# Hand-off of the first weight chunk's hi/lo split between ScalarE and VectorE at kernel start

A Trainium2 kernel in raw Bass, reviewed for correctness before it was run.

## The reference

~~~python
import math
import jax, jax.numpy as jnp
from jax import lax
import numpy as np
D_MODEL = 2048
BATCH = 1
SEQ = 256
DEPTH = 2
N_A = DEPTH // 2
N_B = DEPTH - N_A
DA_HEADS = 8
DA_HEAD_DIM = 128
DA_ROT = DA_HEAD_DIM // 4
DA_QKV = 3 * DA_HEADS * 2 * DA_HEAD_DIM
MLA_HEADS = 16
Q_LORA = 384
KV_LORA = 512
QK_NOPE = 128
QK_ROPE = 64
V_DIM = 128
D_FF = 4 * D_MODEL
ROPE_THETA = 500000.0
Q_BLOCK = 128
NORM_EPS = 1e-6
SUBLN_EPS = 1e-5
kernel_name = "yoco_diffattn_mla_hybrid"
def rms_norm(x, g, eps=NORM_EPS):
    xf = x.astype(jnp.float32)
    y = xf * lax.rsqrt(jnp.mean(xf * xf, axis=-1, keepdims=True) + eps)
    return (y * g.astype(jnp.float32)).astype(x.dtype)
def rope_cos_sin(positions, rot_dim, dtype):
    inv = ROPE_THETA ** (-jnp.arange(0, rot_dim, 2, dtype=jnp.float32) / rot_dim)
    ang = positions.astype(jnp.float32)[..., None] * inv
    return jnp.cos(ang).astype(dtype), jnp.sin(ang).astype(dtype)
def apply_rope(x, cos, sin):
    x1, x2 = jnp.split(x, 2, axis=-1)
    return jnp.concatenate([x1 * cos - x2 * sin, x2 * cos + x1 * sin], axis=-1)
def partial_rope(x, cos, sin, rot):
    return jnp.concatenate([apply_rope(x[..., :rot], cos, sin), x[..., rot:]], axis=-1)
def to_blocks(t):
    B, S = t.shape[:2]
    return jnp.moveaxis(t.reshape((B, S // Q_BLOCK, Q_BLOCK) + t.shape[2:]), 1, 0)
def from_blocks(t):
    t = jnp.moveaxis(t, 0, 1)
    return t.reshape((t.shape[0], t.shape[1] * t.shape[2]) + t.shape[3:])
def causal_softmax(s, blk_idx, seq):
    q_pos = blk_idx * Q_BLOCK + jnp.arange(Q_BLOCK)
    mask = jnp.arange(seq)[None, :] <= q_pos[:, None]
    return jax.nn.softmax(jnp.where(mask, s, -jnp.inf), axis=-1)
def diff_attention_core(q1, q2, k1, k2, v, lam):
    S = q1.shape[1]
    scale = DA_HEAD_DIM ** -0.5
    def block(args):
        qa, qb, i = args
        s1 = jnp.einsum('bqhd,bkhd->bhqk', qa, k1, preferred_element_type=jnp.float32) * scale
        s2 = jnp.einsum('bqhd,bkhd->bhqk', qb, k2, preferred_element_type=jnp.float32) * scale
        a = causal_softmax(s1, i, S) - lam * causal_softmax(s2, i, S)
        return jnp.einsum('bhqk,bkhe->bqhe', a.astype(v.dtype), v)
    out = lax.map(block, (to_blocks(q1), to_blocks(q2), jnp.arange(S // Q_BLOCK)))
    return from_blocks(out)
def diff_attention(h, w_qkv, lam_vecs, subln_g, w_o, cos, sin, layer_idx):
    B, S, _ = h.shape
    n_qk = DA_HEADS * 2 * DA_HEAD_DIM
    q, k, v = jnp.split(h @ w_qkv, [n_qk, 2 * n_qk], axis=-1)
    c, s_ = cos[:, :, None, :], sin[:, :, None, :]
    q = partial_rope(q.reshape(B, S, 2 * DA_HEADS, DA_HEAD_DIM), c, s_, DA_ROT)
    k = partial_rope(k.reshape(B, S, 2 * DA_HEADS, DA_HEAD_DIM), c, s_, DA_ROT)
    q = q.reshape(B, S, DA_HEADS, 2, DA_HEAD_DIM)
    k = k.reshape(B, S, DA_HEADS, 2, DA_HEAD_DIM)
    v = v.reshape(B, S, DA_HEADS, 2 * DA_HEAD_DIM)
    lam_init = 0.8 - 0.6 * math.exp(-0.3 * layer_idx)
    lv = lam_vecs.astype(jnp.float32)
    lam = jnp.exp(jnp.sum(lv[0] * lv[1])) - jnp.exp(jnp.sum(lv[2] * lv[3])) + lam_init
    o = diff_attention_core(q[..., 0, :], q[..., 1, :], k[..., 0, :], k[..., 1, :], v, lam)
    o = rms_norm(o, subln_g, eps=SUBLN_EPS) * (1.0 - lam_init)
    return o.reshape(B, S, DA_HEADS * 2 * DA_HEAD_DIM) @ w_o
def shared_latent_kv(x, kv_in_norm_g, w_dkv, kv_norm_g, w_ukv, cos, sin):
    B, S, _ = x.shape
    kv_a = rms_norm(x, kv_in_norm_g) @ w_dkv
    c_kv = rms_norm(kv_a[..., :KV_LORA], kv_norm_g)
    k_rope = apply_rope(kv_a[..., KV_LORA:], cos, sin)
    kv = (c_kv @ w_ukv).reshape(B, S, MLA_HEADS, QK_NOPE + V_DIM)
    return kv[..., :QK_NOPE], k_rope, kv[..., QK_NOPE:]
def mla_core(q_nope, q_rope, k_nope, k_rope, v):
    S = q_nope.shape[1]
    scale = (QK_NOPE + QK_ROPE) ** -0.5
    def block(args):
        qn, qr, i = args
        s = (jnp.einsum('bqhd,bkhd->bhqk', qn, k_nope, preferred_element_type=jnp.float32)
             + jnp.einsum('bqhr,bkr->bhqk', qr, k_rope, preferred_element_type=jnp.float32)) * scale
        p = causal_softmax(s, i, S)
        return jnp.einsum('bhqk,bkhd->bqhd', p.astype(v.dtype), v)
    out = lax.map(block, (to_blocks(q_nope), to_blocks(q_rope), jnp.arange(S // Q_BLOCK)))
    return from_blocks(out)
def mla_attention(h, w_dq, q_norm_g, w_uq, w_o, k_nope, k_rope, v, cos, sin):
    B, S, _ = h.shape
    cq = rms_norm(h @ w_dq, q_norm_g)
    q = (cq @ w_uq).reshape(B, S, MLA_HEADS, QK_NOPE + QK_ROPE)
    q_rope = apply_rope(q[..., QK_NOPE:], cos[:, :, None, :], sin[:, :, None, :])
    o = mla_core(q[..., :QK_NOPE], q_rope, k_nope, k_rope, v)
    return o.reshape(B, S, MLA_HEADS * V_DIM) @ w_o
def sq_relu_mlp(h, w_up, w_down):
    return jnp.square(jax.nn.relu(h @ w_up)) @ w_down
def setup_inputs(seed: int = 0) -> dict:
    key = jax.random.key(seed)
    ks = jax.random.split(key, 24)
    f32 = jnp.float32
    def w(k, shape, fan_in):
        return jax.random.normal(k, shape, f32) * (fan_in ** -0.5)
    def gain(k, shape):
        return 1.0 + 0.02 * jax.random.normal(k, shape, f32)
    return {
        "x": jax.random.normal(ks[0], (BATCH, SEQ, D_MODEL), f32),
        "positions": jnp.broadcast_to(jnp.arange(SEQ, dtype=jnp.int32), (BATCH, SEQ)),
        "a_norm_g": gain(ks[1], (N_A, D_MODEL)),
        "a_w_qkv": w(ks[2], (N_A, D_MODEL, DA_QKV), D_MODEL),
        "a_lambda": 0.1 * jax.random.normal(ks[3], (N_A, 4, DA_HEAD_DIM), f32),
        "a_subln_g": gain(ks[4], (N_A, 2 * DA_HEAD_DIM)),
        "a_w_o": w(ks[5], (N_A, DA_HEADS * 2 * DA_HEAD_DIM, D_MODEL), DA_HEADS * 2 * DA_HEAD_DIM),
        "kv_in_norm_g": gain(ks[6], (D_MODEL,)),
        "w_dkv": w(ks[7], (D_MODEL, KV_LORA + QK_ROPE), D_MODEL),
        "kv_norm_g": gain(ks[8], (KV_LORA,)),
        "w_ukv": w(ks[9], (KV_LORA, MLA_HEADS * (QK_NOPE + V_DIM)), KV_LORA),
        "b_norm_g": gain(ks[10], (N_B, D_MODEL)),
        "b_w_dq": w(ks[11], (N_B, D_MODEL, Q_LORA), D_MODEL),
        "b_q_norm_g": gain(ks[12], (N_B, Q_LORA)),
        "b_w_uq": w(ks[13], (N_B, Q_LORA, MLA_HEADS * (QK_NOPE + QK_ROPE)), Q_LORA),
        "b_w_o": w(ks[14], (N_B, MLA_HEADS * V_DIM, D_MODEL), MLA_HEADS * V_DIM),
        "mlp_norm_g": gain(ks[15], (DEPTH, D_MODEL)),
        "w_up": w(ks[16], (DEPTH, D_MODEL, D_FF), D_MODEL),
        "w_down": w(ks[17], (DEPTH, D_FF, D_MODEL), D_FF),
        "final_norm_g": gain(ks[18], (D_MODEL,)),
    }
def reference(x, positions, a_norm_g, a_w_qkv, a_lambda, a_subln_g, a_w_o,
              kv_in_norm_g, w_dkv, kv_norm_g, w_ukv,
              b_norm_g, b_w_dq, b_q_norm_g, b_w_uq, b_w_o,
              mlp_norm_g, w_up, w_down, final_norm_g):
    cos_a, sin_a = rope_cos_sin(positions, DA_ROT, x.dtype)
    cos_b, sin_b = rope_cos_sin(positions, QK_ROPE, x.dtype)
    k_nope = k_rope = v = None
    for l in range(DEPTH):
        if l < N_A:
            x = x + diff_attention(rms_norm(x, a_norm_g[l]), a_w_qkv[l], a_lambda[l],
                                   a_subln_g[l], a_w_o[l], cos_a, sin_a, l)
        else:
            j = l - N_A
            if j == 0:
                k_nope, k_rope, v = shared_latent_kv(x, kv_in_norm_g, w_dkv, kv_norm_g,
                                                     w_ukv, cos_b, sin_b)
            x = x + mla_attention(rms_norm(x, b_norm_g[j]), b_w_dq[j], b_q_norm_g[j],
                                  b_w_uq[j], b_w_o[j], k_nope, k_rope, v, cos_b, sin_b)
        x = x + sq_relu_mlp(rms_norm(x, mlp_norm_g[l]), w_up[l], w_down[l])
    return rms_norm(x, final_norm_g)
_drawn_inputs = setup_inputs
def setup_inputs(seed=0):
    import zlib
    import numpy as np
    out = dict(_drawn_inputs(seed))
    spreads = {}
    factors = {'a_subln_g': 4.101,
     'kv_in_norm_g': 8.0,
     'kv_norm_g': 8.0,
     'b_norm_g': 8.0,
     'b_q_norm_g': 8.0,
     'mlp_norm_g': 2.714,
     'final_norm_g': 2.868}
    for name, (base, spread) in spreads.items():
        noise = np.random.default_rng([zlib.crc32(name.encode()), seed]).standard_normal(out[name].shape)
        drawn = base * np.exp(spread * noise) if base else spread * noise
        out[name] = __import__('jax').numpy.asarray(drawn.astype(out[name].dtype))
    for name, factor in factors.items():
        out[name] = (out[name] * factor).astype(out[name].dtype)
    return out
~~~

## The kernel before

This version passed the check below.

Parts that the change does not touch are left out, as marked.

~~~python
from contextlib import ExitStack
import concourse.bass as bass
import numpy as np
from concourse import mybir
F32 = mybir.dt.float32
F32R = mybir.dt.float32r
I32 = mybir.dt.int32
ALU = mybir.AluOpType
ACT = mybir.ActivationFunctionType
AX = mybir.AxisListType
P = 128
SEQ, D = 256, 2048
TT = SEQ // P
KC = D // P
NB = 512
DFF = 4 * D
DA_HEADS, DA_DIM, DA_ROT = 8, 128, 32
MLA_HEADS, Q_LORA, KV_LORA, NOPE, ROPE, VDIM = 16, 384, 512, 128, 64, 128
THETA = 500000.0
EPS, SUB_EPS = 1e-6, 1e-5
LAM_INIT = 0.2
DA_SCALE = float(DA_DIM) ** -0.5
MLA_SCALE = float(NOPE + ROPE) ** -0.5
MASKED = -3.0e38
KEYS = P + 2 * P
DA_PAIRS = DA_HEADS // 2
QUARTERS = DFF // D
JB = D // NB
MLA_PAIRS = MLA_HEADS // 2
MLA_GROUPS = MLA_HEADS // 4
MLA_CHUNKS = (4, 3, 3, 4)
B_QKV = 0
B_WO = B_QKV + 3 * DA_PAIRS
B_MLP = [B_WO + JB, 0]
B_DKV = B_MLP[0] + 2 * JB * QUARTERS
B_RQ = B_DKV + 1
B_MLA = B_RQ + 1
B_BWO = B_MLA + MLA_GROUPS
B_MLP[1] = B_BWO + JB
B_END = B_MLP[1] + 2 * JB * QUARTERS
U_UP, U_QUARTER = JB // 2, JB
U_WO = (2 * DA_PAIRS, DA_PAIRS)
U_MLP = [(U_WO[0] + 2, U_WO[1] + 2), None]
U_DKV = (U_MLP[0][0] + U_QUARTER * QUARTERS, U_MLP[0][1] + U_QUARTER * QUARTERS)
U_MLA = (U_DKV[0] + 1, U_DKV[1] + 1)
U_BWO = (U_MLA[0] + 2 * MLA_GROUPS, U_MLA[1] + 2 * MLA_GROUPS)
U_MLP[1] = (U_BWO[0] + 2, U_BWO[1] + 2)
FIRST = 8
G_A, G_MLP, G_KVIN, G_B, G_KV, G_Q, G_SUB, G_END, G_PAD = 0, (16, 32), 48, 64, 80, 84, 87, 89, 96
V_INIT, V_WO, V_MLP0, V_BWO, V_MLP1 = 0, 4, 8, 12, 16
TWO_PI = 2 * np.pi
# ... lines 52 to 59 left out
def rope_frequencies():
    a = np.float32(THETA) ** (-np.arange(0, DA_ROT, 2, dtype=np.float32) / np.float32(DA_ROT))
    b = np.float32(THETA) ** (-np.arange(0, ROPE, 2, dtype=np.float32) / np.float32(ROPE))
    return np.tile(np.concatenate([a, b]).astype(np.float32)[None], (P, 1))
# ... lines 64 to 71 left out
def trunk(nc, x, positions, a_w_qkv, a_lambda, a_w_o, w_dkv, w_ukv, b_w_dq, b_w_uq, b_w_o, w_up, w_down,
# ... lines 73 to 75 left out
    W_QKV, W_O, W_BO = chunked(a_w_qkv[0]), chunked(a_w_o[0]), chunked(b_w_o[0])
    W_UP = [chunked(w_up[l]) for l in range(2)]
    W_DOWN = [chunked(w_down[l]) for l in range(2)]
    W_DKV, W_DQ, W_UKV, W_UQ = chunked(w_dkv), chunked(b_w_dq[0]), chunked(w_ukv), chunked(b_w_uq[0])
    x_tok = x[0].rearrange("(t p) n -> p t n", p=P)
    out_tok = out[0].rearrange("(t p) n -> p t n", p=P)
    with ExitStack() as ctx:
        def sb(name, shape, dt=F32):
            return ctx.enter_context(nc.sbuf_tensor(name, shape, dt))
        def psum(name, shape):
            return ctx.enter_context(nc.psum_tensor(name, shape, F32))
        def sem(name):
            return ctx.enter_context(nc.semaphore(name))
        xs = sb("xs", [P, TT, D])
        opA = sb("opA", [P, KC, 2, SEQ], F32R)
        opB = sb("opB", [P, KC, 2, SEQ], F32R)
        raw = sb("raw", [P, 4, 4, NB])
        whi = sb("whi", [P, 8, NB], F32R)
        wlo = sb("wlo", [P, 8, NB], F32R)
        stage = sb("stage", [P, TT, NB])
# ... lines 96 to 169 left out
        raw_ready = [sem(f"raw_ready{r}") for r in range(4)]
        chunk_in = [sem(f"chunk_in{c}") for c in range(FIRST)]
        half_in = [sem(f"half_in{r}") for r in range(2, 4)]
        first_hi = sem("first_hi")
        first_lo = sem("first_lo")
        mla_in = [sem(f"mla_in{r}") for r in range(4)]
        dq_ready = [sem(f"dq_ready{r}") for r in range(4)]
# ... lines 177 to 252 left out
        def _(sp):
            def quad(b, r, src, first=False):
                if not first:
                    sp.wait_ge(lo_ready, 8 * b + 2 * r - 6)
                sp.dma_start(raw[:, r, 0:src.shape[1], 0:src.shape[2]], src).then_inc(raw_ready[r], 16)
            def whole(b, w, col, row=0):
                for r in range(4):
                    quad(b, r, w[:, bass.ds(row + 4 * r, 4), bass.ds(col, NB)])
            def qkv(p, first):
                if first:
# ... lines 263 to 265 left out
                    def first_rows(c0, c1, landed):
                        c = c0 % 4
                        sp.dma_start(raw[:, c0 // 4, c:c + c1 - c0, :], W_QKV[:, c0:c1, 0:NB]).then_inc(landed, 16)
                    sp.dma_start(gains_x0[:], gains_x[:, 0:G_PAD + SEQ]).then_inc(gains_in, 16)
                    xT_cols(1, 2, xT_in[0])
                    first_rows(1, 2, chunk_in[1])
                    for c in range(2, FIRST, 2):
                        xT_cols(c, c + 2, xT_in[c // 2])
                        first_rows(c, c + 1, chunk_in[c])
                        first_rows(c + 1, c + 2, raw_ready[c // 4] if c % 4 == 2 else chunk_in[c + 1])
                    for r in range(2, 4):
                        xT_cols(4 * r, 4 * r + 2, xT_in[2 * r])
# ... lines 278 to 306 left out
            for r in range(4):
                quad(B_RQ, r, W_DKV[:, 4 * r:4 * r + 4, KV_LORA:KV_LORA + ROPE])
                sp.dma_start(raw[:, r, :, ROPE:ROPE + Q_LORA], W_DQ[:, 4 * r:4 * r + 4, :]).then_inc(dq_ready[r], 16)
            W_K, W_V = (W_UKV.rearrange("p c (h a n) -> p c h a n", a=2, n=P)[:, :, :, a, :] for a in range(2))
            W_UQH = W_UQ.rearrange("p c (h n) -> p c h n", n=NOPE + ROPE)
            def heads_quad(b, r, src):
                sp.wait_ge(lo_ready, 8 * b + 2 * r - 6)
                chunks, heads, n = src.shape[1:]
                for c in range(chunks):
                    sp.dma_start(raw[:, r, c, 0:heads * n].rearrange("p (h n) -> p h n", h=heads),
                                 src[:, c]).then_inc(
                                     mla_in[r] if c < chunks - 1 else raw_ready[r], 16)
# ... lines 319 to 364 left out
        def _(pe):
# ... lines 366 to 369 left out
            def half_tok(b, hf, s, op, n=NB, chunks=2, first=False, last=False, uses=0, by_tile=False):
# ... lines 371 to 375 left out
                for c, t in order:
                    if first and c == 0:
                        wait_bank(s, uses, t)
                    a_hi, a_lo = (op[c][i][:, P * t:P * t + P] for i in range(2))
                    w_hi, w_lo = whi[:, place + c, 0:n], wlo[:, place + c, 0:n]
                    o = acc[s][:, t, 0:n]
                    mm(o, a_hi, w_hi, start=first and c == 0, stop=False)
# ... lines 383 to 385 left out
            def two_halves(b, hf, s, op, first=False, last=False, uses=0):
                for t in range(TT):
                    for h in range(2):
                        pe.wait_ge(lo_ready, 8 * b + hf + h + 1)
                        for c in range(2):
# ... lines 391 to 395 left out
                            o = acc[s][:, t, :]
                            mm(o, a_hi, whi[:, place, :], start=start, stop=False)
                            mm(o, a_hi, wlo[:, place, :], start=False, stop=False)
                            done = mm(o, a_lo, whi[:, place, :], start=False, stop=end)
                            if end and t == 0:
                                done.then_inc(bank0_done, 1)
# ... lines 402 to 425 left out
            def first_chunks():
                for c in range(FIRST):
                    halves = [slice(P * t, P * t + P) for t in range(TT)]
                    pe.wait_ge(xT_hi, c + 1)
                    if c % 2 == 0:
                        pe.wait_ge(first_hi, c // 2 + 1)
                    else:
                        pe.wait_ge(hi_ready, c // 2 + 1)
                    for t in range(TT):
                        mm(acc[0][:, t, :], opA[:, c, 0, halves[t]], whi[:, c, :], start=c == 0, stop=False)
                    if c % 2 == 0:
                        pe.wait_ge(first_lo, c // 2 + 1)
                    else:
                        pe.wait_ge(lo_ready, c // 2 + 1)
# ... lines 440 to 442 left out
                    for t in range(TT):
                        done = mm(acc[0][:, t, :], opA[:, c, 1, halves[t]], whi[:, c, :], start=False, stop=False)
                    if c % 2:
                        done.then_inc(pe_halves, 1)
# ... lines 447 to 496 left out
            def qkv(p, first):
                b = B_QKV + 3 * p
                prev = None if first else p - 1
                if first:
                    first_chunks()
                    for hf in range(FIRST // 2, 6):
                        pe.wait_ge(xT_lo, 2 * hf + 2)
                        half_tok(b, hf, 0, chunks_of(opA, 2 * hf))
# ... lines 505 to 528 left out
            def last_block(b, s, uses, other_uses):
                for hf in range(4):
                    half_tok(b, hf, s, chunks_of(opB, 2 * hf), first=hf == 0, uses=uses, by_tile=hf == 0)
                def products(o, t, hf, cols, alone, end):
                    pe.wait_ge(lo_ready, 8 * b + hf + 1)
                    for c in range(2):
                        a_hi, a_lo = (opB[:, 2 * hf + c, i, P * t:P * t + P] for i in range(2))
                        w_hi, w_lo = whi[:, 2 * (hf % 4) + c, cols], wlo[:, 2 * (hf % 4) + c, cols]
                        mm(o, a_hi, w_hi, start=alone and c == 0, stop=False)
                        mm(o, a_hi, w_lo, start=False, stop=False)
# ... lines 539 to 548 left out
            def mlp(l, v_in):
# ... lines 550 to 566 left out
                for j in range(JB):
                    s, ps = (j + 1) % 2, j % 2
                    if l == 1 and j == JB - 1:
                        last_block(B_MLP[l] + 2 * JB * q + JB + j, s, u[s] + U_QUARTER * q + U_UP + j // 2,
                                   u[ps] + U_QUARTER * q + U_UP + (j - 1) // 2 + 1)
                        continue
                    block_tok(B_MLP[l] + 2 * JB * q + JB + j, s, u[s] + U_QUARTER * q + U_UP + j // 2, opB,
                              ready=hidden_ready(q))
# ... lines 575 to 597 left out
            def half_heads(b, hf, s, op, first, last, uses):
# ... lines 599 to 602 left out
                for c, (c_hi, c_lo) in enumerate(op):
                    for h in range(4):
                        w_hi, w_lo = (w[:, place + c, P * h:P * h + P] for w in (whi, wlo))
                        o = acc[s][:, h // 2, SEQ * (h % 2):SEQ * (h % 2) + SEQ]
                        mm(o, w_hi, c_hi, start=first and c == 0 and h % 2 == 0, stop=False, skip_group_check=True)
# ... lines 608 to 705 left out
        def _(act):
            fn = nc.scalar.activation
            def split(b, hf, kind=None):
# ... lines 709 to 719 left out
                    act.wait_ge(pe_halves, 8 * b + hf - 3)
                if kind in ("dkv", "rq"):
                    for c in range(2):
                        k = 4 * r + c0 + c
                        parts = [(0, NB, G_KVIN)] if kind == "dkv" else [(0, ROPE, G_KVIN), (ROPE, ROPE + Q_LORA, G_B)]
                        for n0, n1, g in parts:
                            done = fn(whi[:, place + c, n0:n1], raw[:, r, c0 + c, n0:n1], ACT.Copy,
                                      scale=gains[:, g + k:g + k + 1])
                else:
                    n = 4 * ROPE if kind == "mla" and r == 2 else NB
                    ch = 2 - hf % 2 if kind == "mla" and r in (1, 2) else 2
                    done = fn(whi[:, place:place + ch, 0:n], raw[:, r, c0:c0 + ch, 0:n], ACT.Copy)
                done.then_inc(hi_ready, 1)
            def body(b, asides=None, kind=None, nxt=None, end=11):
                for hf in range(3, end):
                    if hf < 8:
                        split(b, hf, kind)
                    else:
                        split(b + 1, hf - 8, nxt)
                    if asides and hf in asides:
                        asides[hf]()
            def used(b):
                act.wait_ge(pe_halves, 8 * b + 8)
            def x_squares(v, s, uses):
                j = v % JB
                for t in range(TT):
                    act.wait_ge(drained[s], 2 * uses + t - 1)
                    act.wait_ge(xsq, 2 * v + t - 1)
                    fn(junk[:, t, :], xs[:, t, NB * j:NB * j + NB], ACT.Square,
                       accum_out=xss[:, v // JB, t, j:j + 1]).then_inc(xsq, 1)
            def x_hi(v, gain):
                act.wait_ge(x_turns, v - JB + 1)
                c = JB * (v % JB)
                if gain is None:
                    fn(opA[:, c:c + 4, 0, :], x_turned, ACT.Copy).then_inc(xT_hi, 4)
                    return
                for k in range(4):
                    fn(opA[:, c + k, 0, :], x_turned[:, k, :], ACT.Copy,
                       scale=gains[:, gain + c + k:gain + c + k + 1]).then_inc(xT_hi, 1)
            def start_tables():
                act.wait_ge(trig_step, 15)
                tables = ((cosA, 1, 0, 16, 1.0, 1.0), (sinA, 0, 0, 16, -1.0, 1.0), (cosB, 1, 16, 32, 1.0, 1.0),
                          (sinB, 0, 16, 32, -1.0, 1.0))
                for tab, k, f0, n, s0, s1 in tables:
                    fn(tab[:, :, 0:n], trig[:, k, :, f0:f0 + n], ACT.Sin, scale=s0)
                    fn(tab[:, :, n:2 * n], trig[:, k, :, f0:f0 + n], ACT.Sin, scale=s1).then_inc(tables_ready, 1)
                act.wait_ge(lam_step, 2)
                fn(lam_s[:, 2:4], lam_s[:, 0:2], ACT.Exp).then_inc(lam_step, 1)
            def x_first_chunk(c):
                fn(opA[:, c, 0, :], xT[:, c, :] if c else x0, ACT.Copy,
                   scale=gains[:, G_A + c:G_A + c + 1]).then_inc(xT_hi, 1)
            def x_first(i):
                act.wait_ge(xT_in[i], 16)
                x_first_chunk(2 * i)
                x_first_chunk(2 * i + 1)
            def x_first_squares(i):
                act.wait_ge(xT_lo, 4 * i + 4)
                if i == 0:
                    act.wait_ge(xT_first, 16)
                fn(xT[:, 4 * i:4 * i + 4, :], xT[:, 4 * i:4 * i + 4, :], ACT.Square).then_inc(xsq, 2)
            def first_split(c, done):
                if c % 4 < 3:
                    act.wait_ge(chunk_in[c], 16)
                else:
                    act.wait_ge(raw_ready[c // 4], 16)
                fn(whi[:, c, :], raw[:, c // 4, c % 4, :], ACT.Copy).then_inc(done, 1)
            act.dma_start(raw[:, 0, 0, :], W_QKV[:, 0, 0:NB]).then_inc(chunk_in[0], 16)
            act.wait_ge(const_ready, 1)
            fn(rope_a[:, 0, 0, 0:4], neg_half[:], ACT.Copy)
            for c in range(FIRST):
                if c == 0:
                    act.wait_ge(gains_in, 16)
                else:
                    act.wait_ge(xT_in[c // 2], 16)
                x_first_chunk(c)
                if c % 2 == 0:
                    first_split(c, first_hi)
                else:
                    first_split(c, hi_ready)
            def drain_scaled(b, s, dst, scale, n=NB):
                act.wait_ge(bank0_done, b + 1)
                for t in range(TT):
                    if t:
                        used(b)
                    fn(dst(t), acc[s][:, t, 0:n], ACT.Copy, scale=scale(t)).then_inc(drained[s], 1)
            def drain_qkv(b, s, dst, i=None):
                act.wait_ge(rs_ready, 1)
                if i is not None and not (isinstance(i, int) and i == 0):
                    act.wait_ge(qkT_done, i)
                drain_scaled(b, s, lambda t: dst[:, t, :], lambda t: rs[:, 0, t:t + 1])
            def drain_v(b, t):
                if t:
                    used(b)
                else:
                    act.wait_ge(bank0_done, b + 1)
                fn(v_hl[:, 0, t, :], acc[0][:, t, :], ACT.Copy, scale=rs[:, 0, t:t + 1]).then_inc(v_hi, 1)
            def both(b0, n=2):
                return sides[:, b0:b0 + n, :].rearrange("p b (h t) -> p (b h) t", h=2)
            def copy_q(p, turned):
                act.wait_ge(qkT_done, 2 * p + 1)
                fn(q_first[:], turned[:, :, 0:P], ACT.Copy)
                fn(q_hi, turned[:, :, P:SEQ], ACT.Copy).then_inc(qkT_ready, 1)
            def copy_k(p):
                act.wait_ge(qkT_done, 2 * p + 2)
                fn(k_first[:], both(2)[:, :, 0:P], ACT.Copy)
                fn(k_hi, both(2), ACT.Copy).then_inc(qkT_ready, 1)
            def exps(maps_before, maps, banks, scale):
                for m in maps:
                    act.wait_ge(bias_ready, maps_before + m + 1)
                    for t, (c0, c1) in enumerate(((0, P), (P, KEYS))):
                        done = fn(prob[:, banks[m], c0:c1], prob[:, banks[m], c0:c1], ACT.Exp, scale=scale,
                                  bias=bias[:, banks[m], t:t + 1], accum_out=rowsum[:, banks[m], t:t + 1])
                    done.then_inc(exp_done, 1)
            def copy_attnT(heads_before, b0, dst):
                for h in range(2):
                    act.wait_ge(attnT_done, heads_before + h + 1)
                    fn(dst[:, h, :], side[b0 + h][:, 0:KEYS], ACT.Copy).then_inc(attnT_ready, 1)
            def o_squares(p):
                for h in range(2):
                    act.wait_ge(pv_done, 2 * p + h + 1)
                    for t in range(TT):
                        done = fn(junk[:, h, SEQ * t:SEQ * t + SEQ], side[h][:, SEQ * t:SEQ * t + SEQ], ACT.Square,
                                  accum_out=oss[:, 2 * h + t:2 * h + t + 1])
                done.then_inc(oss_ready, 1)
            def o_scale(p):
                act.wait_ge(ors_ready, p + 1)
                for t in range(TT):
                    done = fn(o_da[:, t, 1, :], side[1][:, SEQ * t:SEQ * t + SEQ], ACT.Copy,
                              scale=ors[:, 2 + t:3 + t])
                done.then_inc(o_ready[1], 1)
            def o_hi(p, turned):
                for h in range(2):
                    act.wait_ge(oT_done, 2 * p + h + 1)
                    for e in range(2):
                        fn(opB[:, bass.ds(4 * p + 2 * h + e, 1), 0, :], turned[:, 2 * h + e:2 * h + e + 1, :],
                           ACT.Copy, scale=gains[:, G_SUB + e:G_SUB + e + 1]).then_inc(opB_hi, 1)
            def qkv(p, first, last=False):
                b = B_QKV + 3 * p
                pv = None if first else p - 1
                def squares_after_x(c, i):
                    x_first(c)
                    x_first_squares(i)
                if first:
                    x_first(4)
                    split(b, 4)
                    x_first(5)
                    split(b, 5)
                    squares_after_x(6, 1)
                    split(b, 6)
                    squares_after_x(7, 2)
                    split(b, 7)
# ... lines 871 to 1084 left out
            act.dma_start(out_tok[:, 1, 3 * NB:4 * NB], y_last[:, 1, :]).then_inc(out_done, 16)
        @block.vector
        def _(dve):
            tt_, ts_, stt = nc.vector.tensor_tensor, nc.vector.tensor_scalar, nc.vector.scalar_tensor_tensor
            def split(b, hf, kind=None):
                r = hf // 2
                c0, place = 2 * (hf % 2), 2 * (hf % 4)
                dve.wait_ge(hi_ready, 8 * b + hf + 1)
                if kind in ("dkv", "rq"):
                    for c in range(2):
                        k = 4 * r + c0 + c
                        parts = [(0, NB, G_KVIN)] if kind == "dkv" else [(0, ROPE, G_KVIN), (ROPE, ROPE + Q_LORA, G_B)]
                        for n0, n1, g in parts:
                            done = stt(out=wlo[:, place + c, n0:n1], in0=raw[:, r, c0 + c, n0:n1],
                                       scalar=gains[:, g + k:g + k + 1], in1=whi[:, place + c, n0:n1].bitcast(F32),
                                       op0=ALU.mult, op1=ALU.subtract)
                else:
                    n = 4 * ROPE if kind == "mla" and r == 2 else NB
                    ch = 2 - hf % 2 if kind == "mla" and r in (1, 2) else 2
                    done = tt_(wlo[:, place:place + ch, 0:n], raw[:, r, c0:c0 + ch, 0:n],
                               whi[:, place:place + ch, 0:n].bitcast(F32), ALU.subtract)
                done.then_inc(lo_ready, 1)
            def body(b, asides=None, kind=None, nxt=None, end=11):
# ... lines 1108 to 1116 left out
            def turn(dest, src, tokens):
                for a in tokens:
                    for c in range(4):
                        rows, cols = (slice(32 * k, 32 * k + 32) for k in (a, c))
                        done = nc.vector.transpose(
                            dest[cols].rearrange("p f (t n) -> p f t n", t=TT)[:, :, :, rows],
                            src[rows].rearrange("p t (f n) -> p f t n", f=4)[:, :, :, cols])
# ... lines 1124 to 1145 left out
            def stream_stats(t, squared):
                dve.wait_ge(xsq, 2 * JB * (t + 1))
                nc.vector.tensor_reduce(xms[:, t, :], xss[:, t, :, :], AX.X, ALU.add).then_inc(xstat, 1)
                dve.wait_ge(xstat, 2 * t + 1)
                ts_(xms2[:, t, :], xms[:, t, :], 1.0 / D, EPS, ALU.mult, ALU.add).then_inc(xstat, 1)
                if squared:
                    dve.wait_ge(xstat, 2 * t + 2)
                    nc.vector.reciprocal(rs[:, t, :], xms2[:, t, :]).then_inc(rs_ready, 1)
            n_trig = [0]
            def step(ins):
                n_trig[0] += 1
                ins.then_inc(trig_step, 1)
                dve.wait_ge(trig_step, n_trig[0])
            def angles():
                dve.wait_ge(small_in, 48)
                tt_(lam_rows[:, 0:4:2, :], lam_rows[:, 0:4:2, :], lam_rows[:, 1:4:2, :], ALU.mult).then_inc(lam_step, 1)
                step(nc.vector.tensor_copy(pos_f[:], pos_i[:]))
                dve.wait_ge(lam_step, 1)
                nc.vector.tensor_reduce(lam_s[:, 0:2], lam_rows[:, 0:4:2, :], AX.X, ALU.add).then_inc(lam_step, 1)
                for k in range(2):
                    for t in range(TT):
                        last_angle = ts_(trig[:, k, t, :], invf[:], pos_f[:, t:t + 1], None, ALU.mult)
                step(last_angle)
                ts_(turns[:, 0], trig[:, 0], 1.0 / TWO_PI, None, ALU.mult)
                step(ts_(turns[:, 1], trig[:, 1], 1.0 / TWO_PI, 0.25, ALU.mult, ALU.add))
            def whole_turns():
                magic = 1.5 * 2.0 ** 23
                step(ts_(turns, turns, magic, None, ALU.add))
                step(ts_(turns, turns, magic, None, ALU.subtract))
                step(nc.vector.tensor_copy(turns_hi[:], turns))
                step(tt_(turns_lo, turns, turns_hi[:].bitcast(F32), ALU.subtract))
                minus_turns(two_pi[:1])
            def minus_turns(parts):
                for part in parts:
                    for turn in (turns_hi[:].bitcast(F32), turns_lo):
                        step(stt(out=trig, in0=turn, scalar=-part, in1=trig, op0=ALU.mult, op1=ALU.add))
            def last_angles():
                minus_turns(two_pi[1:])
                step(ts_(trig[:, 1], trig[:, 1], float(np.pi / 2), None, ALU.add))
                step(ts_(trig, trig, 3.1415925, -3.1415925, ALU.min, ALU.max))
            two_pi = twelve_bit_parts(TWO_PI, 3)
            def start_lambda():
                dve.wait_ge(lam_step, 3)
                tt_(lam_s[:, 4:5], lam_s[:, 3:4], lam_s[:, 2:3], ALU.subtract).then_inc(lam_step, 1)
                dve.wait_ge(lam_step, 4)
                ts_(lam_s[:, 5:6], lam_s[:, 4:5], LAM_INIT, None, ALU.subtract).then_inc(lam_step, 1)
                dve.wait_ge(tables_ready, 4)
            neg_lam = lam_s[:, 5:6]
            def other_gains():
                ts_(gains[:, G_SUB:G_END], gains[:, G_SUB:G_END], 1.0 - LAM_INIT, None, ALU.mult).then_inc(gains_ready, 1)
            def x_first_chunk(c):
                dve.wait_ge(xT_hi, c + 1)
                stt(out=opA[:, c, 1, :], in0=xT[:, c, :] if c else x0, scalar=gains[:, G_A + c:G_A + c + 1],
                    in1=opA[:, c, 0, :].bitcast(F32), op0=ALU.mult, op1=ALU.subtract).then_inc(xT_lo, 1)
            def x_first(i):
                x_first_chunk(2 * i)
                x_first_chunk(2 * i + 1)
            def x_first_sum(i):
                quads = [xT[:, 4 * c:4 * c + 4, :].rearrange("p c t -> p (c t)") for c in (1, 2, 3, 0)]
                dve.wait_ge(xsq, 2 * i + 2)
                if i == 1:
                    tt_(sum_sb[:], quads[0], quads[1], ALU.add).then_inc(x_sums, 1)
                else:
                    dve.wait_ge(x_sums, i - 1)
                    tt_(sum_sb[:], sum_sb[:], quads[i], ALU.add).then_inc(x_sums, 1)
            def x_fold_sums():
                for k, n in enumerate((2 * SEQ, SEQ)):
                    dve.wait_ge(x_sums, 3 + k)
                    tt_(sum_sb[:, 0:n], sum_sb[:, 0:n], sum_sb[:, n:2 * n], ALU.add).then_inc(x_sums, 1)
            def first_stats():
                dve.wait_ge(xstat, 1)
                ts_(xms2[:, 0, :], side[3][:, 0:TT], 1.0 / D, EPS, ALU.mult, ALU.add).then_inc(xstat, 1)
            def first_split(c, ready, done):
                dve.wait_ge(ready, c // 2 + 1)
                tt_(wlo[:, c, :], raw[:, c // 4, c % 4, :], whi[:, c, :].bitcast(F32), ALU.subtract).then_inc(done, 1)
            nc.vector.memset(junk[:, 0, 0:P], 0.0).then_inc(zeros_ready, 1)
            for c in range(FIRST):
                x_first_chunk(c)
                if c % 2 == 0:
                    first_split(c, first_hi, first_lo)
                else:
                    first_split(c, hi_ready, lo_ready)
            def rotate(view, cos, sin, heads, width, i, dest=None):
                h = width // 2
                def b(tab, c0, c1):
                    return tab[:, :, c0:c1].unsqueeze(2).to_broadcast([P, TT, heads, c1 - c0])
                a = rope_a[:].rearrange("p t h w -> p t (h w)")[:, :, 0:heads * width].rearrange(
                    "p t (h w) -> p t h w", h=heads)
                c = rope_b[:].rearrange("p t h w -> p t (h w)")[:, :, 0:heads * width].rearrange(
                    "p t (h w) -> p t h w", h=heads)
                tt_(a, view, b(cos, 0, width), ALU.mult).then_inc(rope_parts, 1)
                tt_(c[:, :, :, 0:h], view[:, :, :, h:width], b(sin, 0, h), ALU.mult).then_inc(rope_parts, 1)
                tt_(c[:, :, :, h:width], view[:, :, :, 0:h], b(sin, h, width), ALU.mult).then_inc(rope_parts, 1)
                dve.wait_ge(rope_parts, 3 * i + 3)
                if dest is None:
                    tt_(view, a, c, ALU.add).then_inc(roped, 1)
                else:
                    shape = [P, TT, 2, width]
                    tt_(dest.rearrange("p t (h w) -> p t h w", h=2), a.to_broadcast(shape), c.to_broadcast(shape),
                        ALU.add).then_inc(roped, 1)
            def rope_qk(p, k):
                dve.wait_ge(drained[k], (4 if k == 0 else 2) * p + 2)
                if not (isinstance(p, int) and p == 0 and k == 0):
                    dve.wait_ge(roped, 2 * p + k)
                rotate(stage[:].rearrange("p t (h w) -> p t h w", w=DA_DIM)[:, :, :, 0:DA_ROT], cosA, sinA, 4,
                       DA_ROT, 2 * p + k)
            def softmax_bias(maps_before, m, bank, scale):
                dve.wait_ge(scores_done, maps_before + m + 1)
                tt_(prob[:, m, :], bank[:, 0:KEYS], mask[:], ALU.add).then_inc(masked, 1)
                dve.wait_ge(masked, maps_before + m + 1)
                nc.vector.tensor_reduce(nmax[:, m, 0:1], prob[:, m, 0:P], AX.X, ALU.max)
                nc.vector.tensor_reduce(nmax[:, m, 1:2], prob[:, m, P:KEYS], AX.X, ALU.max).then_inc(maxed, 1)
                dve.wait_ge(maxed, maps_before + m + 1)
                ts_(bias[:, m, :], nmax[:, m, :], -scale, None, ALU.mult).then_inc(bias_ready, 1)
            def both(b0, n=2):
                return sides[:, b0:b0 + n, :].rearrange("p b (h t) -> p (b h) t", h=2)
            def q_turn(p, tokens):
                dve.wait_ge(roped, 2 * p + 1)
                done = turn(da_turned, stage, tokens)
                if 3 in tokens:
                    done.then_inc(qkT_done, 1)
            def o_turn(p, tokens):
                for h in range(2):
                    dve.wait_ge(o_ready[h], p + 1)
                dve.wait_ge(qkT_lo, 2 * p + 3)
                done = turn(da_turned, o_da.rearrange("p t h n -> p t (h n)"), tokens)
                if 3 in tokens:
                    done.then_inc(oT_done, 2)
            def q_low(p, turned):
                dve.wait_ge(qkT_ready, 2 * p + 1)
                tt_(q_lo, turned[:, :, P:SEQ], q_hi.bitcast(F32), ALU.subtract).then_inc(qkT_lo, 1)
            def k_low(p):
                dve.wait_ge(qkT_ready, 2 * p + 2)
                tt_(k_lo, both(2), k_hi.bitcast(F32), ALU.subtract).then_inc(qkT_lo, 1)
            def da_attnT_lo(p):
                for h in range(2):
                    dve.wait_ge(attnT_ready, 2 * p + h + 1)
                    tt_(attnT_hl[:, 1, h, :], side[2 + h][:, 0:KEYS], attnT_hl[:, 0, h, :].bitcast(F32),
                        ALU.subtract).then_inc(attnT_lo, 1)
            def v_lo(p, t):
                dve.wait_ge(v_hi, TT * p + t + 1)
                stt(out=v_hl[:, 1, t, :], in0=acc[0][:, t, :], scalar=rs[:, 0, t:t + 1],
                    in1=v_hl[:, 0, t, :].bitcast(F32), op0=ALU.mult, op1=ALU.subtract).then_inc(drained[0], 1)
            def da_softmax(p, maps):
                for m in maps:
                    softmax_bias(4 * p, m, side[m], DA_SCALE)
            def da_weights(p):
                dve.wait_ge(exp_done, 4 * p + 4)
                nc.vector.reciprocal(rinv[:], rowsum[:]).then_inc(rinv_ready, 1)
                dve.wait_ge(rinv_ready, p + 1)
                ts_(rneg[:], rinv[:], neg_lam, None, ALU.mult).then_inc(rneg_ready, 1)
                tiles = [(h, t, c0, c1) for h in range(2) for t, (c0, c1) in enumerate(((0, P), (P, KEYS)))]
# ... lines 1298 to 1322 left out
            def qkv(p, first, last=False):
# ... lines 1324 to 1328 left out
                if first:
                    for hf in range(FIRST // 2, 8):
                        x_first(hf)
                        split(b, hf)
# ... lines 1333 to 1411 left out
            def mlp(l, v_in, v_out, nxt):
# ... lines 1413 to 1455 left out
                for j in range(JB):
# ... lines 1457 to 1463 left out
                    if l == 1 and j == JB - 1:
                        for hf in range(3, 8):
                            split(b, hf)
                            if hf in asides:
                                asides[hf]()
                        continue
                    body(b, asides, nxt=nxt if j == JB - 1 else None)
                    add_scaled(b, s, 2 * (u[s] + U_QUARTER * q + U_UP + j // 2), slice(NB * j, NB * j + NB))
# ... lines 1472 to 1514 left out
            def mla_softmax(g, pr):
                maps = 4 * DA_PAIRS + 4 * g
                for m in (2 * pr, 2 * pr + 1):
                    dve.wait_ge(scores_done, maps + m + 1)
                    tt_(prob[:, m, :], side[m][:, 0:KEYS], mask[:], ALU.add).then_inc(masked, 1)
                    dve.wait_ge(masked, maps + m + 1)
                    nc.vector.tensor_reduce(nmax[:, m, 0:1], prob[:, m, 0:P], AX.X, ALU.max)
                    nc.vector.tensor_reduce(nmax[:, m, 1:2], prob[:, m, P:KEYS], AX.X, ALU.max).then_inc(maxed, 1)
                    dve.wait_ge(maxed, maps + m + 1)
                    tt_(bias[:, m, :], nmax[:, m, :], q_scale[:, 1, :], ALU.mult).then_inc(bias_ready, 1)
            def mla_weights(g, pr):
                for m in (2 * pr, 2 * pr + 1):
                    dve.wait_ge(exp_done, 4 * DA_PAIRS + 4 * g + m + 1)
                    nc.vector.reciprocal(rinv[:, m, :], rowsum[:, m, :]).then_inc(rinv_ready, 1)
                    dve.wait_ge(rinv_ready, DA_PAIRS + 4 * g + m + 1)
                    for t, (c0, c1) in enumerate(((0, P), (P, KEYS))):
# ... lines 1531 to 1590 left out
            dve.wait_ge(xsq, 2 * (V_MLP1 + JB - 1))
            nc.vector.tensor_reduce(xms[:, 4, :], xss[:, 4, :, 0:JB - 1], AX.X, ALU.add).then_inc(xstat, 1)
            dve.wait_ge(xstat, 9)
            ts_(xms_most[:], xms[:, 4, :], 1.0 / D, EPS, ALU.mult, ALU.add).then_inc(xstat, 1)
# ... lines 1595 to 1624 left out
_INS = ["x", "positions", "a_w_qkv", "a_lambda", "a_w_o", "w_dkv", "w_ukv", "b_w_dq", "b_w_uq", "b_w_o", "w_up",
        "w_down", "final_norm_g"]
def kernel(**inputs):
# ... lines 1628 to 1632 left out
    for name in _INS + list(laid_out):
        a = np.ascontiguousarray(laid_out[name] if name in laid_out else inputs[name])
        arrays[f"in_{name}"] = a
        args.append(nc.dram_tensor(f"in_{name}", a.shape, mybir.dt.from_np(a.dtype), kind="ExternalInput").ap())
    arrays["in_freqs"] = rope_frequencies()
    args.append(nc.dram_tensor("in_freqs", (P, 48), F32, kind="ExternalInput").ap())
    args.append(nc.dram_tensor("out_0", (1, SEQ, D), F32, kind="ExternalOutput").ap())
# ... lines 1640 to 1643 left out
~~~

## The change

At start-up ScalarE rounds the first eight weight chunks and also scales the first x chunks, so the first matmul waits behind its queue. The change gives the rounding of weight chunk 0 to VectorE, which is idle until the first x chunk is ready. VectorE waits for the chunk's DMA, copies it into `whi` as float32r, subtracts to get `wlo`, and then goes on with the x residuals. ScalarE skips chunk 0 and starts its weight work at chunk 1.

~~~diff
--- before.py
+++ after.py
@@ -791,8 +791,10 @@
                     act.wait_ge(gains_in, 16)
                 else:
                     act.wait_ge(xT_in[c // 2], 16)
                 x_first_chunk(c)
+                if c == 0:
+                    continue
                 if c % 2 == 0:
                     first_split(c, first_hi)
                 else:
                     first_split(c, hi_ready)
@@ -1218,9 +1220,13 @@
             def first_split(c, ready, done):
                 dve.wait_ge(ready, c // 2 + 1)
                 tt_(wlo[:, c, :], raw[:, c // 4, c % 4, :], whi[:, c, :].bitcast(F32), ALU.subtract).then_inc(done, 1)
             nc.vector.memset(junk[:, 0, 0:P], 0.0).then_inc(zeros_ready, 1)
-            for c in range(FIRST):
+            dve.wait_ge(chunk_in[0], 16)
+            nc.vector.tensor_copy(whi[:, 0, :], raw[:, 0, 0, :]).then_inc(first_hi, 1)
+            first_split(0, first_hi, first_lo)
+            x_first_chunk(0)
+            for c in range(1, FIRST):
                 x_first_chunk(c)
                 if c % 2 == 0:
                     first_split(c, first_hi, first_lo)
                 else:
~~~

## The check

The check is the build for the chip, then a run in the instruction-level simulator with its race detector on. The run must end, and the outputs must be finite and agree with the reference within bounds. The ways it can end:

A. it passes
B. a data race: two accesses to the same memory (SBUF, PSUM or DRAM) that nothing orders, a PSUM bank conflict among them
C. a semaphore race: a wait that different increments can meet, or an increment or clear that is not ordered with a wait and can change what the wait sees
D. deadlock or hang: instructions wait on each other for ever, whether the build finds the cycle, the simulator stops, or the run times out
E. NaN or inf turns up in an output or on the way
F. wrong values: finite, but they differ from the reference by more than the check allows
G. a read of memory that was never written or still holds another tile's data, or an access out of bounds
H. the build refuses the kernel: no space, an operand or instruction that the hardware rules do not allow, or a check of the builder such as low-precision accumulation
I. the chip stops the program with an error

## The review, before the run

**`first_hi`, the place of least trust.** Before the change every increment of `first_hi` came from ScalarE in program order, for chunks 0, 2, 4 and 6. A value of at least k therefore proved that the first k even chunks were written. Now the increments come from two engines. VectorE gives one, `nc.vector.tensor_copy(whi[:, 0, :], raw[:, 0, 0, :]).then_inc(first_hi, 1)`. ScalarE gives three, at c = 2, 4 and 6, through `first_split(c, first_hi)`.

The question is whether anything orders VectorE's increment before ScalarE's first one. ScalarE's path to c = 2 is:
- `const_ready`, then `gains_in` and x chunk 0
- `xT_in[0]` and x chunk 1, then `chunk_in[1]` and weight chunk 1
- `xT_in[1]` and x chunk 2, then `chunk_in[2]` and the increment of `first_hi`

No wait on that path is on a VectorE result. VectorE's path is the memset, `dve.wait_ge(chunk_in[0], 16)` and the copy. ScalarE issues the DMA behind `chunk_in[0]` but no longer waits for it anywhere in this loop. The two increments are unordered.

The waits worked out:
- TensorE at c = 0 waits `first_hi` >= 1 and then reads `whi[:, 0, :]`. ScalarE's c = 2 increment alone can meet this wait while chunk 0 is still unwritten.
- VectorE's `first_split(0, first_hi, first_lo)` also waits for 1. ScalarE can meet that too, so the wait no longer proves that VectorE's own copy has completed. The Trainium skill's VectorE page says a same-engine read after write needs a semaphore, so this wait is needed.
- At c = 2 the wait is for 2. VectorE's one plus ScalarE's c = 2 meets it, and so does ScalarE's c = 2 plus c = 4. The c = 4 wait for 3 has the same ambiguity. Only the c = 6 wait for 4 needs every increment.

In likely timing, chunk 0's DMA is issued first and VectorE increments well before ScalarE reaches c = 2. The values would then be right. A detector that asks which increments can meet a wait should still object, because the count is shared by unordered producers. Another semaphore shared between engines, `lam_step`, is chained: ScalarE waits for 2 before adding the third, and VectorE waits for 3. `o_ready[h]` is kept as separate semaphores. `first_hi` has neither protection.

**Totals.** `first_hi` still ends at 4, `first_lo` at 4, and `hi_ready` still counts odd chunks only. Later thresholds of the form `8 * b + hf + 1` do not move.

**Deadlock.** VectorE first waits for `chunk_in[0]`, from a DMA that ScalarE issues before any wait. It then waits for its own increment, then for `xT_hi` >= 1 from ScalarE's c = 0 trip. No cycle appears.

**Reuse of `raw[:, 0]`.** The next load into it waits for `lo_ready` >= 2. VectorE gives that after its copy and subtraction of chunk 0, so the new reader is covered.

**Reuse of `whi[:, 0]`.** ScalarE's `split(b, 4)` waits on `pe_halves`. TensorE increments that after waiting for `first_lo` and using chunk 0. This chain is intact once the `first_hi` waits mean what they should.

**`chunk_in[0]`.** It has one DMA of 16 and its waiter moves to VectorE. This is safe.

**x chunk 0.** VectorE now computes it after the weight residual and still waits for `xT_hi` >= 1. `gains` and `x0` are ordered through ScalarE's wait on `gains_in`.

**Dtype and numerics.** VectorE already writes float32r in `wlo`, and `turns_hi` looks like the same copy-then-subtract scheme. The low part is subtracted from whatever high part was written, so the split stays consistent. Shapes match at `[P, NB]`. No new memory or PSUM is used.

Chances: A 10%, B 8%, C 77%, D 1%, E 1%, F 1%, G 1%, H 1%, I 0%.

Forecast: C.

## The result

The version failed with a semaphore race.

~~~text
SemaphoreRace: Activation (I-6595) increments semaphore 114:first_hi from 1 to 2 and is not ordered after DVE (I-9197)'s wait for it >= 1, which can be met by DVE (I-9195) (incremented it to 1) and also by this update: on hardware the wait may pass after either.
~~~

## The repair

A later version passed the same check. Against the failing version:

~~~diff
--- before.py
+++ after.py
@@ -164,18 +164,19 @@
         turns_lo = prob[:, 2, :].rearrange("p (s w) -> p s w", s=2)[:, :, 0:TT * 48].rearrange(
             "p s (t f) -> p s t f", t=TT)
         turns_hi = sb("turns_hi", [P, 2, TT, 48], F32R)
         acc = [psum(f"acc{s}", [P, 2, NB]) for s in range(2)]
         sides = psum("side", [P, 4, NB])
         side = [sides[:, i, :] for i in range(4)]
         raw_ready = [sem(f"raw_ready{r}") for r in range(4)]
         chunk_in = [sem(f"chunk_in{c}") for c in range(FIRST)]
         half_in = [sem(f"half_in{r}") for r in range(2, 4)]
+        w0_hi = sem("w0_hi")
         first_hi = sem("first_hi")
         first_lo = sem("first_lo")
         mla_in = [sem(f"mla_in{r}") for r in range(4)]
         dq_ready = [sem(f"dq_ready{r}") for r in range(4)]
         x_in = sem("x_in")
         gains_in = sem("gains_in")
         xT_first = sem("xT_first")
         xT_in = [sem(f"xT_in{i}") for i in range(KC // 2)]
         small_in = sem("small_in")
@@ -421,20 +422,22 @@
                 for _ in range(n):
                     mm(side[2][:, 0:P], junk[:, 0, 0:P], junk[:, 0, 0:P], start=True, stop=True)
             pe.wait_ge(zeros_ready, 1)
             keep_busy(10)
             pe.wait_ge(const_ready, 5)
             def first_chunks():
                 for c in range(FIRST):
                     halves = [slice(P * t, P * t + P) for t in range(TT)]
                     pe.wait_ge(xT_hi, c + 1)
-                    if c % 2 == 0:
-                        pe.wait_ge(first_hi, c // 2 + 1)
+                    if c == 0:
+                        pe.wait_ge(w0_hi, 1)
+                    elif c % 2 == 0:
+                        pe.wait_ge(first_hi, c // 2)
                     else:
                         pe.wait_ge(hi_ready, c // 2 + 1)
                     for t in range(TT):
                         mm(acc[0][:, t, :], opA[:, c, 0, halves[t]], whi[:, c, :], start=c == 0, stop=False)
                     if c % 2 == 0:
                         pe.wait_ge(first_lo, c // 2 + 1)
                     else:
                         pe.wait_ge(lo_ready, c // 2 + 1)
                     for t in range(TT):
@@ -786,24 +789,22 @@
             act.dma_start(raw[:, 0, 0, :], W_QKV[:, 0, 0:NB]).then_inc(chunk_in[0], 16)
             act.wait_ge(const_ready, 1)
             fn(rope_a[:, 0, 0, 0:4], neg_half[:], ACT.Copy)
             for c in range(FIRST):
                 if c == 0:
                     act.wait_ge(gains_in, 16)
                 else:
                     act.wait_ge(xT_in[c // 2], 16)
                 x_first_chunk(c)
-                if c == 0:
-                    continue
-                if c % 2 == 0:
+                if c % 2:
+                    first_split(c, hi_ready)
+                elif c:
                     first_split(c, first_hi)
-                else:
-                    first_split(c, hi_ready)
             def drain_scaled(b, s, dst, scale, n=NB):
                 act.wait_ge(bank0_done, b + 1)
                 for t in range(TT):
                     if t:
                         used(b)
                     fn(dst(t), acc[s][:, t, 0:n], ACT.Copy, scale=scale(t)).then_inc(drained[s], 1)
             def drain_qkv(b, s, dst, i=None):
                 act.wait_ge(rs_ready, 1)
                 if i is not None and not (isinstance(i, int) and i == 0):
@@ -1211,32 +1212,32 @@
                     dve.wait_ge(x_sums, i - 1)
                     tt_(sum_sb[:], sum_sb[:], quads[i], ALU.add).then_inc(x_sums, 1)
             def x_fold_sums():
                 for k, n in enumerate((2 * SEQ, SEQ)):
                     dve.wait_ge(x_sums, 3 + k)
                     tt_(sum_sb[:, 0:n], sum_sb[:, 0:n], sum_sb[:, n:2 * n], ALU.add).then_inc(x_sums, 1)
             def first_stats():
                 dve.wait_ge(xstat, 1)
                 ts_(xms2[:, 0, :], side[3][:, 0:TT], 1.0 / D, EPS, ALU.mult, ALU.add).then_inc(xstat, 1)
-            def first_split(c, ready, done):
-                dve.wait_ge(ready, c // 2 + 1)
+            def first_split(c, ready, n, done):
+                dve.wait_ge(ready, n)
                 tt_(wlo[:, c, :], raw[:, c // 4, c % 4, :], whi[:, c, :].bitcast(F32), ALU.subtract).then_inc(done, 1)
             nc.vector.memset(junk[:, 0, 0:P], 0.0).then_inc(zeros_ready, 1)
             dve.wait_ge(chunk_in[0], 16)
-            nc.vector.tensor_copy(whi[:, 0, :], raw[:, 0, 0, :]).then_inc(first_hi, 1)
-            first_split(0, first_hi, first_lo)
+            nc.vector.tensor_copy(whi[:, 0, :], raw[:, 0, 0, :]).then_inc(w0_hi, 1)
+            first_split(0, w0_hi, 1, first_lo)
             x_first_chunk(0)
             for c in range(1, FIRST):
                 x_first_chunk(c)
                 if c % 2 == 0:
-                    first_split(c, first_hi, first_lo)
+                    first_split(c, first_hi, c // 2, first_lo)
                 else:
-                    first_split(c, hi_ready, lo_ready)
+                    first_split(c, hi_ready, c // 2 + 1, lo_ready)
             def rotate(view, cos, sin, heads, width, i, dest=None):
                 h = width // 2
                 def b(tab, c0, c1):
                     return tab[:, :, c0:c1].unsqueeze(2).to_broadcast([P, TT, heads, c1 - c0])
                 a = rope_a[:].rearrange("p t h w -> p t (h w)")[:, :, 0:heads * width].rearrange(
                     "p t (h w) -> p t h w", h=heads)
                 c = rope_b[:].rearrange("p t h w -> p t (h w)")[:, :, 0:heads * width].rearrange(
                     "p t (h w) -> p t h w", h=heads)
                 tt_(a, view, b(cos, 0, width), ALU.mult).then_inc(rope_parts, 1)
~~~

## Which parts matter

Each of these was run through the same check:

- only the part of the repair at lines 173 to 173 (from `first_hi = sem("first_hi")`) of the failing version: failed with a semaphore race, as before
- only the part of the repair at lines 795 to 800 (from `if c == 0:`) of the failing version: failed with a semaphore race, as before
- the repair without its part at lines 430 to 431 (from `if c % 2 == 0:`) of the failing version: failed with a data race ("RaceCondition: Single-core race (core 0) / READ(whi) without proper synchronization with prior op WRITE(whi) which is DVE instruction #2, but this READ is only synchronized with DVE instructions through #1. / Prior Instruction I-9195 : DVE TensorCopy wait:S[chunk_in0]>=16 out=[dt.float32r@whi_set:[[4096, 128], [1, 512]]] in=[dt.float32@raw_set:[[8192, 128], [1, 512]]]  update:S[w0_hi]++1")
- the repair without its part at lines 795 to 800 (from `if c == 0:`) of the failing version: passed the check

## Why

**The fault.** The change moves one increment of `first_hi` from ScalarE to VectorE and leaves the other three on ScalarE. VectorE increments it in `nc.vector.tensor_copy(whi[:, 0, :], raw[:, 0, 0, :]).then_inc(first_hi, 1)`. ScalarE increments it in `first_split(c, first_hi)` at c = 2, 4 and 6.

Two waits for 1 are meant to prove that `whi[:, 0, :]` is written. One is VectorE's, in `first_split(0, first_hi, first_lo)`. The other is TensorE's `pe.wait_ge(first_hi, c // 2 + 1)` at c = 0.

ScalarE's path to its c = 2 increment holds waits on `const_ready`, `gains_in`, `xT_in` and `chunk_in[1]`, `chunk_in[2]`. With chunk 0 skipped, nothing shown on that path waits for VectorE's copy or for `chunk_in[0]`. ScalarE's first increment can therefore come before VectorE's and meet either wait.

**The message.** I-9195 is the VectorE increment, and the only one in the printed code is the copy. I-9197 carries VectorE's wait for >= 1, which is the `first_split(0, ...)` wait. In the simulated order the copy came first, so ScalarE's earliest increment, at c = 2, took the count from 1 to 2. The checker objects that this update could also have satisfied that wait.

Thresholds 2, 3 and 4 are weaker suspects. VectorE contributes only one, so a count of 2 always includes ScalarE's c = 2, a count of 3 its c = 4, and a count of 4 its c = 6. Different increments can meet 2 and 3, but the chunk being waited for is written either way. The wait for 1 is the one that does not prove its chunk is written. Whether the checker would also report the others is not shown.

**The repair.** The copy now increments a new semaphore, `w0_hi`. VectorE waits for it in `first_split(0, w0_hi, 1, first_lo)` and TensorE in `pe.wait_ge(w0_hi, 1)`. `first_hi` is left to ScalarE alone, and the thresholds at c = 2, 4 and 6 drop to `c // 2`, that is 1, 2 and 3. Each semaphore has one in-order producer again. This cures the fault: TensorE's read and VectorE's own read now follow the write.

**What the partial runs decide.**
- Declaring the semaphore alone fails as before, and so does rewriting ScalarE's `if` alone.
- The repair without the ScalarE rewrite passes, so that rewrite only restyles the loop.
- The repair without TensorE's part fails with a data race. TensorE still waits for `first_hi` >= 1, which is now ScalarE's c = 2 increment, and reads `whi[:, 0, :]` unordered with the copy. By arithmetic its c = 6 wait for 4 could not be met by the three increments printed; that run stopped at the race first, so this is not run.

**Not settled.** VectorE's part was not isolated in a run. By reading, it removes the shared producer, and its lowered thresholds are needed because `first_hi` now ends at 3. Adding a ScalarE wait for `first_hi` >= 1 before its c = 2 increment might also order the producers; not run.

## On a chip

It could do harm on a chip: if ScalarE's c = 2 increment came first, TensorE could multiply by a `whi[:, 0, :]` not yet written, and VectorE could subtract before its copy was visible. This rests on the code, on the Trainium skill's page "DMA: Bandwidth & Descriptors" (nothing orders DMAs across engines, so chunk 0 may land late), and on its page "VectorE: DVE Perf Modes" (a same-engine read after write without a semaphore was measured stale). The simulated run had the copy first, so how often a chip would show it is not known.

## The review in hindsight

The review was right in cause and letter. The deciding step was listing ScalarE's waits up to c = 2 and concluding "No wait on that path is on a VectorE result", then checking who else could meet the wait for 1. It named the exact wait in the tool's message, "VectorE's `first_split(0, first_hi, first_lo)` also waits for 1", and TensorE's c = 0 wait, which the partial run without TensorE's part shows must move too. It also judged rightly that likely timing would give the intended order and that the checker would object all the same.

One thing it left unsaid: different increments can meet thresholds 2 and 3, as it states, but they differ from threshold 1 in what they prove. VectorE supplies only one increment, so a count of 2 always contains ScalarE's c = 2, and a count of 3 its c = 4. Those waits still prove their own chunk; only the wait for 1 does not.

## What to carry to other kernels

When one trip of a loop moves to another engine, look at every semaphore that trip incremented: when its producers are not ordered with each other, a count short of the total need not prove which work is done. For each wait, ask whether some other set of increments can reach the threshold without the one that is meant. If so, give the moved producer its own semaphore, and change every consumer's wait and threshold together: here, leaving TensorE's waits as they were turned the semaphore race into a data race.
